# Pool projection of the first three heads moved to split float32r products, with its buffers, waits and step counts

A Trainium2 kernel in raw Bass, reviewed for correctness before it was run.

## The reference

~~~python
import jax, jax.numpy as jnp
from jax import lax
import numpy as np
D_MODEL = 1024
BATCH = 1
SEQ = 1024
DEPTH = 1
DEC_BATCH = 8
DEC_SEQ = 1
PAST_LEN = 8192
PAGE_SIZE = 128
EPS = 1e-6
POOL_GROUPS = 4
POOL_IN = D_MODEL // 2
POOL_GC = POOL_IN // POOL_GROUPS
POOL_OUT_GC = D_MODEL // POOL_GROUPS
POOL_WINDOWS = (2, 4, 8, 16)
POOL_HIST = max(POOL_WINDOWS) - 1
RET_HEADS = 4
RET_DK = D_MODEL // 8
RET_DV = D_MODEL // RET_HEADS
RET_CHUNK = 128
ROPE_BASE = 10000.0
N_GROUPS = 4
EXPERTS_PER_GROUP = 8
N_EXPERTS = N_GROUPS * EXPERTS_PER_GROUP
TOP_K_EXPERT = 2
D_EXPERT = D_MODEL // 4
MOE_BLOCK = 128
QK_W = RET_HEADS * RET_DK
V_W = RET_HEADS * RET_DV
IN_SPLITS = (POOL_IN, POOL_IN + QK_W, POOL_IN + 2 * QK_W, POOL_IN + 2 * QK_W + V_W, POOL_IN + 2 * QK_W + V_W + D_MODEL)
IN_WIDTH = POOL_IN + 2 * QK_W + V_W + 2 * D_MODEL
kernel_name = 'hybrid_pool_retention_hmoe_step'
def rmsnorm(x, g):
    xf = x.astype(jnp.float32)
    inv = lax.rsqrt(jnp.mean(xf * xf, axis=-1, keepdims=True) + EPS)
    return (xf * inv * g.astype(jnp.float32)).astype(x.dtype)
def rotary(x, pos):
    half = x.shape[-1] // 2
    freqs = ROPE_BASE ** (-jnp.arange(half, dtype=jnp.float32) / half)
    ang = pos[:, None] * freqs[None, :]
    cos = jnp.cos(ang)[None, :, None, :]
    sin = jnp.sin(ang)[None, :, None, :]
    x1, x2 = x[..., :half], x[..., half:]
    return jnp.concatenate([x1 * cos - x2 * sin, x1 * sin + x2 * cos], axis=-1)
def pool_mixer(u, hist, hist_valid, w_pool, pool_scale):
    B, L, _ = u.shape
    full = jnp.concatenate([hist.astype(u.dtype), u], axis=1)
    valid = jnp.concatenate([hist_valid.astype(jnp.float32), jnp.ones((L,), jnp.float32)])
    cs = jnp.pad(jnp.cumsum(full.astype(jnp.float32), axis=1), ((0, 0), (1, 0), (0, 0)))
    cv = jnp.pad(jnp.cumsum(valid), (1, 0))
    hi = POOL_HIST + 1
    groups = []
    for g, w in enumerate(POOL_WINDOWS):
        sl = slice(g * POOL_GC, (g + 1) * POOL_GC)
        s = cs[:, hi:hi + L, sl] - cs[:, hi - w:hi - w + L, sl]
        n = cv[hi:hi + L] - cv[hi - w:hi - w + L]
        groups.append(s / n[None, :, None] - u[:, :, sl].astype(jnp.float32))
    pooled = jnp.stack(groups, axis=2)
    out = jnp.einsum('blgc,gcd->blgd', pooled, w_pool.astype(jnp.float32)).reshape(B, L, D_MODEL)
    out = out * pool_scale.astype(jnp.float32)
    new_hist = full[:, -POOL_HIST:]
    return out, new_hist
def retention(q, k, v, s0):
    B, L, H, _ = q.shape
    C = RET_CHUNK if L % RET_CHUNK == 0 else L
    n = L // C
    log_g = jnp.log(1.0 - jnp.exp2(-5.0 - jnp.arange(H, dtype=jnp.float32)))
    i = jnp.arange(C, dtype=jnp.float32)
    diff = i[:, None] - i[None, :]
    dmask = jnp.where(diff >= 0, jnp.exp(jnp.maximum(diff, 0.0)[None] * log_g[:, None, None]), 0.0)
    xi = jnp.exp((i[:, None] + 1.0) * log_g[None, :])
    zeta = jnp.exp((C - 1.0 - i)[:, None] * log_g[None, :])
    g_chunk = jnp.exp(C * log_g)
    def to_chunks(a):
        return jnp.moveaxis(a.reshape((B, n, C) + a.shape[2:]), 1, 0)
    def step(s, qkv):
        qc, kc, vc = qkv
        scores = jnp.einsum('bihk,bjhk->bhij', qc, kc) * dmask[None]
        o = (jnp.einsum('bhij,bjhv->bihv', scores, vc)
             + jnp.einsum('bihk,bhkv->bihv', qc, s) * xi[None, :, :, None])
        s = g_chunk[None, :, None, None] * s + jnp.einsum('bjhk,bjhv->bhkv', kc * zeta[None, :, :, None], vc)
        return s, o
    s_new, o = lax.scan(step, s0, (to_chunks(q), to_chunks(k), to_chunks(v)))
    o = jnp.moveaxis(o, 0, 1).reshape(B, L, H, v.shape[-1])
    return o, s_new
def head_group_norm(o, gain):
    B, L, H, DV = o.shape
    mu = jnp.mean(o, axis=-1, keepdims=True)
    var = jnp.mean(jnp.square(o - mu), axis=-1, keepdims=True)
    o = (o - mu) * lax.rsqrt(var + EPS)
    return o.reshape(B, L, H * DV) * gain.astype(jnp.float32)
def hier_moe(h, w_grp, w_exp, w1, w3, w2):
    T, D = h.shape
    logits_g = jnp.einsum('td,dg->tg', h, w_grp).astype(jnp.float32)
    p_grp = jax.nn.softmax(logits_g, axis=-1)
    g_idx = jnp.argmax(logits_g, axis=-1)
    p_g = jnp.take_along_axis(p_grp, g_idx[:, None], axis=1)[:, 0]
    logits_e = jnp.einsum('td,dge->tge', h, w_exp).astype(jnp.float32)
    le = jnp.take_along_axis(logits_e, g_idx[:, None, None], axis=1)[:, 0]
    top_v, top_i = lax.top_k(le, TOP_K_EXPERT)
    p_e = jax.nn.softmax(top_v, axis=-1)
    expert = g_idx[:, None] * EXPERTS_PER_GROUP + top_i
    weight = p_g[:, None] * p_e
    A = T * TOP_K_EXPERT
    a_exp = expert.reshape(A).astype(jnp.int32)
    a_w = weight.reshape(A)
    a_tok = jnp.repeat(jnp.arange(T, dtype=jnp.int32), TOP_K_EXPERT)
    order = jnp.argsort(a_exp)
    s_exp, s_tok, s_w = a_exp[order], a_tok[order], a_w[order]
    counts = jnp.bincount(a_exp, length=N_EXPERTS)
    padded = ((counts + MOE_BLOCK - 1) // MOE_BLOCK) * MOE_BLOCK
    pad_end = jnp.cumsum(padded)
    pad_start = pad_end - padded
    start = jnp.cumsum(counts) - counts
    slot = pad_start[s_exp] + (jnp.arange(A, dtype=jnp.int32) - start[s_exp])
    n_blocks = -(-A // MOE_BLOCK) + N_EXPERTS
    n_slots = n_blocks * MOE_BLOCK
    slot_tok = jnp.zeros((n_slots,), jnp.int32).at[slot].set(s_tok)
    slot_w = jnp.zeros((n_slots,), jnp.float32).at[slot].set(s_w)
    block_exp = jnp.minimum(jnp.searchsorted(pad_end, jnp.arange(n_blocks) * MOE_BLOCK, side='right'), N_EXPERTS - 1)
    def run_block(args):
        tok, w, e = args
        xb = h[tok]
        a = jax.nn.silu(xb @ w1[e]) * (xb @ w3[e])
        return ((a @ w2[e]).astype(jnp.float32) * w[:, None]).astype(h.dtype)
    out_blocks = lax.map(run_block, (slot_tok.reshape(n_blocks, MOE_BLOCK), slot_w.reshape(n_blocks, MOE_BLOCK), block_exp))
    return jax.ops.segment_sum(out_blocks.reshape(n_slots, D), slot_tok, num_segments=T)
def layer(x, pool_hist, pool_valid, ret_state, pos0, g_mix, w_in, w_pool, pool_scale, ret_gn, w_out, g_ffn, w_grp, w_exp, w1, w3, w2):
    B, L, _ = x.shape
    h = rmsnorm(x, g_mix)
    z = h @ w_in
    u, q, k, v, ga, gb = jnp.split(z, IN_SPLITS, axis=-1)
    pool_out, new_hist = pool_mixer(u, pool_hist, pool_valid, w_pool, pool_scale)
    pos = (pos0 + jnp.arange(L)).astype(jnp.float32)
    qf = rotary(q.astype(jnp.float32).reshape(B, L, RET_HEADS, RET_DK), pos)
    kf = rotary(k.astype(jnp.float32).reshape(B, L, RET_HEADS, RET_DK), pos) * (RET_DK ** -0.5)
    vf = v.astype(jnp.float32).reshape(B, L, RET_HEADS, RET_DV)
    ret, s_new = retention(qf, kf, vf, ret_state.astype(jnp.float32))
    ret_out = head_group_norm(ret, ret_gn)
    mixed = (jax.nn.sigmoid(ga.astype(jnp.float32)) * pool_out
             + jax.nn.sigmoid(gb.astype(jnp.float32)) * ret_out).astype(x.dtype)
    x = x + mixed @ w_out
    h2 = rmsnorm(x, g_ffn).reshape(B * L, D_MODEL)
    x = x + hier_moe(h2, w_grp, w_exp, w1, w3, w2).reshape(B, L, D_MODEL)
    return x, new_hist, s_new
def setup_inputs(seed: int = 0) -> dict:
    key = jax.random.key(seed)
    ks = jax.random.split(key, 18)
    def nrm(k, shape, scale):
        return jax.random.normal(k, shape, jnp.float32) * scale
    return {
        'x_prompt': nrm(ks[0], (BATCH, SEQ, D_MODEL), 1.0),
        'x_sample': nrm(ks[1], (DEC_BATCH, DEC_SEQ, D_MODEL), 1.0),
        'state_pool': nrm(ks[2], (DEPTH, DEC_BATCH, POOL_HIST, POOL_IN), 1.0),
        'state_ret': nrm(ks[3], (DEPTH, DEC_BATCH, RET_HEADS, RET_DK, RET_DV), 0.5),
        'g_mix': 1.0 + nrm(ks[4], (DEPTH, D_MODEL), 0.05),
        'w_in': nrm(ks[5], (DEPTH, D_MODEL, IN_WIDTH), D_MODEL ** -0.5),
        'w_pool': nrm(ks[6], (DEPTH, POOL_GROUPS, POOL_GC, POOL_OUT_GC), POOL_GC ** -0.5),
        'pool_scale': 1.0 + nrm(ks[7], (DEPTH, D_MODEL), 0.1),
        'ret_gn': 1.0 + nrm(ks[8], (DEPTH, D_MODEL), 0.05),
        'w_out': nrm(ks[9], (DEPTH, D_MODEL, D_MODEL), D_MODEL ** -0.5),
        'g_ffn': 1.0 + nrm(ks[10], (DEPTH, D_MODEL), 0.05),
        'w_grp': nrm(ks[11], (DEPTH, D_MODEL, N_GROUPS), D_MODEL ** -0.5),
        'w_exp': nrm(ks[12], (DEPTH, D_MODEL, N_GROUPS, EXPERTS_PER_GROUP), D_MODEL ** -0.5),
        'w1': nrm(ks[13], (DEPTH, N_EXPERTS, D_MODEL, D_EXPERT), D_MODEL ** -0.5),
        'w3': nrm(ks[14], (DEPTH, N_EXPERTS, D_MODEL, D_EXPERT), D_MODEL ** -0.5),
        'w2': nrm(ks[15], (DEPTH, N_EXPERTS, D_EXPERT, D_MODEL), D_EXPERT ** -0.5),
        'g_final': 1.0 + nrm(ks[16], (D_MODEL,), 0.05),
    }
def reference(x_prompt, x_sample, state_pool, state_ret, g_mix, w_in, w_pool, pool_scale, ret_gn, w_out, g_ffn, w_grp, w_exp, w1, w3, w2, g_final):
    bp = x_prompt.shape[0]
    yp, ys = x_prompt, x_sample
    pool_p, ret_p, pool_s, ret_s = [], [], [], []
    for l in range(DEPTH):
        params = (g_mix[l], w_in[l], w_pool[l], pool_scale[l], ret_gn[l], w_out[l], g_ffn[l], w_grp[l], w_exp[l], w1[l], w3[l], w2[l])
        yp, hp, sp = layer(yp, jnp.zeros((bp, POOL_HIST, POOL_IN), yp.dtype), jnp.zeros((POOL_HIST,), jnp.float32),
                           jnp.zeros((bp, RET_HEADS, RET_DK, RET_DV), jnp.float32), 0, *params)
        ys, hs, ss = layer(ys, state_pool[l], jnp.ones((POOL_HIST,), jnp.float32), state_ret[l], PAST_LEN, *params)
        pool_p.append(hp)
        ret_p.append(sp)
        pool_s.append(hs)
        ret_s.append(ss)
    y_prompt = rmsnorm(yp, g_final)
    y_sample = rmsnorm(ys, g_final)
    new_pool_prompt = jnp.stack(pool_p, axis=0)
    new_ret_prompt = jnp.stack(ret_p, axis=0)
    new_pool_sample = jnp.stack(pool_s, axis=0)
    new_ret_sample = jnp.stack(ret_s, axis=0)
    return (y_prompt, y_sample, new_pool_prompt, new_ret_prompt, new_pool_sample, new_ret_sample)
_drawn_inputs = setup_inputs
def setup_inputs(seed=0):
    import zlib
    import numpy as np
    out = dict(_drawn_inputs(seed))
    spreads = {}
    factors = {}
    for name, (base, spread) in spreads.items():
        noise = np.random.default_rng([zlib.crc32(name.encode()), seed]).standard_normal(out[name].shape)
        drawn = base * np.exp(spread * noise) if base else spread * noise
        out[name] = __import__('jax').numpy.asarray(drawn.astype(out[name].dtype))
    for name, factor in factors.items():
        out[name] = (out[name] * factor).astype(out[name].dtype)
    return out
~~~

## The kernel before

This version passed the check below.

Parts that the change does not touch are left out, as marked.

~~~python
from contextlib import ExitStack
import numpy as np
import concourse.bass as bass
from concourse import mybir
F32 = mybir.dt.float32
F32R = mybir.dt.float32r
BF16 = mybir.dt.bfloat16
I32 = mybir.dt.int32
U32 = mybir.dt.uint32
ALU = mybir.AluOpType
ACT = mybir.ActivationFunctionType
AX = mybir.AxisListType.X
P = 128
D = 1024
KT = D // P
SEQ, NB, NTOK = 1024, 8, 1032
NT = 9
CH = SEQ // P
TC = NTOK // 3
H = 4
DV = 256
EPS = 1e-6
HIST = 15
SPAN = HIST + SEQ + 16 * NB
LAST = NTOK - P
Q3 = 96
NE, EPG, FE = 32, 8, 256
SPILL = 16
HELD = 3
NBLK = NE + SPILL
SLOTS = 4
MAGIC = float(0x5F3759DF)
PAST = 8192
HCW = 2 * P + 16 + 8
HSTEP = 20
HS = 120 + HSTEP * KT
# ... lines 37 to 77 left out
IDENT, BEFORE, ONES, PLACE = 0, P, 2 * P, 3 * P
REV = 4 * P
THR = REV + 8
PAIR = THR + 8
LIVE = PAIR + 2 * NT
TILE = LIVE + 2 * NT
QMASK = TILE + 2 * NT
KMASK = QMASK + NB * 32
IOTA = KMASK + NB
MISC = IOTA + SPILL + 4
# ... lines 88 to 96 left out
class Steps:
    def __init__(self, eng, sem, carrier=None):
        self.eng, self.sem, self.carrier, self.base, self.n = eng, sem, carrier, 0, 0
    def do(self, ins):
        ins.then_inc(self.sem, 1)
        self.n += 1
        self.eng.wait_ge(self.sem, self.base + self.n)
        if self.carrier is not None:
            self.eng.sem_inc(self.carrier, 1)
    def round_(self, start, index, per):
        self.base, self.n = start + index * per, 0
def newton_rsqrt(steps, eng, half, y, t, rounds=3):
# ... lines 109 to 114 left out
NEWTON = 5
# ... lines 116 to 124 left out
def step_kernel(nc, x_prompt, x_sample, state_pool, state_ret, g_mix, w_in, w_pool, pool_scale, ret_gn,
# ... lines 126 to 131 left out
    mixed_d = nc.dram_tensor("mixed_d", [NTOK, D], F32).ap()
    h2_d = nc.dram_tensor("h2_d", [NTOK, D], F32).ap()
    sum_d = nc.dram_tensor("sum_d", [NTOK, D], F32).ap()
    with ExitStack() as ctx:
        def sem(name):
            return ctx.enter_context(nc.semaphore(name))
        banks = [ctx.enter_context(nc.psum_tensor(f"bank{i}", [P, 512], F32)) for i in range(8)]
        base = -(-nc.sbuf_base // 32) * 32
        size = (nc.sbuf_top - base) // 32 * 32
        ctx.enter_context(nc.sbuf_tensor("arena", [P, size // 4], F32))
# ... lines 142 to 170 left out
        wp = rb.place("wp", [P, DV], F32)
        wp_raw = nc.alloc_sbuf_tensor_at("wp_raw", [P, DV], F32, offset=rb.where["qx0"])
        hs = rb.place("hs", [P, HS], F32R)
        ps_b = rb.place("ps_b", [P, DV], F32)
        vb = [rb.place(f"v{i}", [P, DV], F32) for i in range(2)]
        sg = [rb.place(f"sg{i}", [P, 2 * DV], F32) for i in range(2)]
        sgn = [t[:, DV:2 * DV] for t in sg]
        kz = [rb.place(f"kz{i}", [P, P], F32) for i in range(2)]
        scm = [rb.place(f"scm{i}", [P, P], F32) for i in range(2)]
        onorm = rb.place("onorm", [P, DV], F32)
        pgate = rb.place("pgate", [P, DV], F32)
        mixed = [rb.place(f"mixed{i}", [P, DV], F32) for i in range(2)]
        uout = rb.place("uout", [P, 2, P], F32)
        qm = rb.place("qm", [P, NB, 32], F32)
        ps32 = rb.place("ps32", [P, 32], F32)
        hist = nc.alloc_sbuf_tensor_at("hist", [P, P], F32, offset=rb.where["scm1"])
        kblk = nc.alloc_sbuf_tensor_at("kblk", [P, NB, P], F32R, offset=rb.where["line2"])
        kw = nc.alloc_sbuf_tensor_at("kw", [P, P], F32, offset=rb.where["line2"])
        ks = nc.alloc_sbuf_tensor_at("ks", [P, P], F32R, offset=rb.where["kz0"])
        vs = nc.alloc_sbuf_tensor_at("vs", [P, DV], F32R, offset=rb.where["v0"])
        rot = nc.alloc_sbuf_tensor_at("rot", [P, TC], F32, offset=rb.where["line2"])
        rh = Region(nc, at_hT, 2 * KT * NTOK * 4)
        x2 = rh.place("x2", [P, NT, D], F32)
        at_rest = rh.at
        mT = [[rh.place(f"mT_{n}{i}", [P, KT, P], F32R) for n in ("hi", "lo")] for i in range(2)]
        mi = [nc.alloc_sbuf_tensor_at("mixed_in0", [P, D], F32, offset=at_raw),
              rh.place("mixed_in1", [P, D], F32)]
        rw = Region(nc, at_W, 2 * 3 * KT * (P + DV) * 4)
        wo = [[rw.place(f"wo_{n}{k}", [P, D], F32R) for n in ("hi", "lo")] for k in range(KT)]
        rc = Region(nc, at_small, whole.end - at_small)
        xr = [rc.place(f"x_again{i}", [P, D], F32) for i in range(2)]
# ... lines 202 to 282 left out
        SS, MS, RS = 0, 9, 18
        HX, TX = 27, 36
        STAT, MEAN, VAR, GUESS, HALF, TMP, NOW, GCOL, EPSC, GFCOL = 48, 54, 55, 56, 57, 58, 60, 72, 80, 84
        LOGIT, TABLE, TOTAL = 0, 128, 320
        GROUP = 3 * P
        FIRST = [(j, tc) for tc in range(3) for j in range(3)]
# ... lines 289 to 345 left out
        S = {**by_pe, **by_act, **by_dve, **by_pool, **by_sp}
# ... lines 347 to 352 left out
        def after(n):
            return max(n, 0) + 1 if isinstance(n, int) else n + 1
        def carried(eng, who):
            eng.sem_inc(carrier[who], 1)
        block = ctx.enter_context(nc.Block())
# ... lines 358 to 380 left out
        FIRST_PIECES = [*range(6), *range(14, 18), *range(6, 14)]
# ... lines 382 to 421 left out
        ROUND = 2 * SLOTS
        ROUNDS = (NE - 1) // ROUND
# ... lines 424 to 437 left out
        MAIN_USES = [len(range(s, NE, SLOTS)) for s in range(SLOTS)]
        UPS, DOWNS = KT // 2, 2
# ... lines 440 to 444 left out
        SUMS = [16 * len(range(i, NE - HELD, 2)) for i in range(2)]
# ... lines 446 to 471 left out
        ORDER = list(range(CH)) + [CH]
# ... lines 473 to 476 left out
        NORM_GROUPS = ((0, 2), (2, 4), (4, 6), (6, 8), (8, 9))
        TAIL = [step for g, (a, b) in enumerate(NORM_GROUPS)
# ... lines 479 to 481 left out
        def load_mixed(sp, t):
# ... lines 483 to 486 left out
            if t == CH:
                sp.dma_start(mi[s][0:NB, :], mixed_d[SEQ:NTOK, :]).then_inc(mi_in[s], 16)
            else:
                sp.dma_start(mi[s][:, :], mixed_d[t * P:(t + 1) * P, :]).then_inc(mi_in[s], 16)
# ... lines 491 to 500 left out
        def first_loads_c(sp, i):
            if i == 0:
                sp.wait_ge(S["qk_ev"], after(6 * H))
                sp.wait_ge(S["pool_ready"], after(H))
                load_wout_rest(sp, range(3, 5))
                sp.wait_ge(S["w_lo"], after(WOUT0 + 6))
# ... lines 507 to 936 left out
        def stage_c_dve(dve, front, finish_samples, finish_samples_rest):
# ... lines 938 to 1109 left out
            def down_low(b, slot, q):
                dve.wait_ge(S["down_hi"], after(DOWNS * b + q + 1))
                whole_w, hi, lo = down_piece(b, slot, q)
                dve.tensor_tensor(lo, whole_w, hi, ALU.subtract).then_inc(S["down_lo"], 1)
            def x_low(b, s2):
                for n in range(2):
                    dve.wait_ge(S["xT_hi_ev"], after(2 * b + n + 1))
                    hi, lo = (t[:, 4 * n:4 * n + 4, :].rearrange("p k n -> p (k n)") for t in xT[s2])
                    dve.tensor_tensor(lo, banks[n][:, :], hi, ALU.subtract).then_inc(S["xT_lo_ev"], 1)
            def gate(b, s2):
                dve.wait_ge(S["sig2_done"], after(b + 1))
# ... lines 1121 to 1123 left out
            def a_low(b, s2):
                dve.wait_ge(S["aT_hi_ev"], after(b + 1))
                hi, lo = (t[:, :, :].rearrange("p i n -> p (i n)") for t in aT[s2])
                dve.tensor_tensor(lo, banks[4][:, 0:2 * P], hi, ALU.subtract).then_inc(S["aT_lo_ev"], 1)
            def step_m(b, s, g):
                if is_end(b):
# ... lines 1130 to 1160 left out
            def whole_rows():
                for b in range(NE - HELD, NE):
# ... lines 1163 to 1168 left out
                    for n in range(2):
                        dve.wait_ge(S["down_used"], after(4 * b + 2 * n + 2))
                        half = slice(n * 512, (n + 1) * 512)
                        ins = dve.scalar_tensor_tensor(out=rows[:, half], in0=down_bank(b, n),
                                                       scalar=slot_w[:, b:b + 1], in1=rows[:, half],
                                                       op0=ALU.mult, op1=ALU.add)
                    ins.then_inc(S["z_done"], 1)
            def rows_of_held():
                e = [expert_of(b % ROUND, ROUNDS) for b in range(NE - HELD, NE)]
# ... lines 1178 to 1192 left out
            def own_rows():
                dve.wait_ge(z_out, 16 * HELD)
                for b in range(NE - HELD, NE):
# ... lines 1196 to 1199 left out
                    for n in range(2):
                        half = slice(n * 512, (n + 1) * 512)
                        ins = dve.tensor_scalar(rows[:, half], down_bank(b, n), slot_w[:, b:b + 1], None, ALU.mult)
                    ins.then_inc(S["z_done"], 1)
            def spill_list():
                own_rows()
# ... lines 1206 to 1273 left out
        def stage_c_pool(pool):
            last_row = pool.alloc_register("last_row")
            pool.reg_mov(last_row, NTOK - 1)
            for t in range(NT):
                s = t % 2
                pool.wait_ge(S["h2_done"], after(t + 1))
                if t == 2:
# ... lines 1281 to 1283 left out
                    pool.indirect_dma_start(
                        out=junk_f[:, :], out_offset=None, in_=x_p,
                        in_offset=bass.IndirectOffsetOnAxis(ap=no_row[:, :], axis=0),
                        bounds_check=SEQ - 1, oob_is_err=False).then_inc(x2_out, 16)
                if t == CH:
                    pool.dma_start(h2_d[SEQ:NTOK, :], h2[s][0:NB, :]).then_inc(h2_out[s], 16)
                    pool.dma_start(sum_d[SEQ:NTOK, :], x2[0:NB, t, :]).then_inc(x2_out, 16)
                else:
                    pool.dma_start(h2_d[t * P:(t + 1) * P, :], h2[s][:, :]).then_inc(h2_out[s], 16)
# ... lines 1293 to 1297 left out
            def gather(b, slot, used, index):
# ... lines 1299 to 1311 left out
                pool.indirect_dma_start(
                    out=xg[slot][:, :], out_offset=None, in_=h2_d,
                    in_offset=bass.IndirectOffsetOnAxis(ap=index, axis=0),
                    bounds_check=last_row, oob_is_err=False).then_inc(xg_in[slot], 16)
            def scatter(b, s, g, index):
                s2 = s % 2
# ... lines 1318 to 1326 left out
                pool.indirect_dma_start(
                    out=sum_d, out_offset=bass.IndirectOffsetOnAxis(ap=index, axis=0),
                    in_=yb[s2][:, :], in_offset=None,
                    bounds_check=last_row, oob_is_err=False, compute_op=ALU.add).then_inc(sum_out[s2], 16)
            def step_m(b, s, g):
                gather(b, s % SLOTS, uses(s, g), icol[s][:, :])
# ... lines 1333 to 1341 left out
            for b in range(NE - HELD, NE):
                pool.wait_ge(xg_in[b % SLOTS], 16 * MAIN_USES[b % SLOTS])
                pool.wait_ge(S["xt2_mm"], after(2 * b + 2))
                pool.indirect_dma_start(out=xg[b % SLOTS][:, :], out_offset=None, in_=sum_d,
                                        in_offset=indexed(idx_tok[:, b:b + 1]),
                                        bounds_check=last_row, oob_is_err=False).then_inc(xg_in[b % SLOTS], 16)
            for i, b in enumerate(range(NE - HELD, NE)):
                pool.wait_ge(S["z_done"], after(i + 1))
                pool.indirect_dma_start(out=mixed_d, out_offset=indexed(idx_tok[:, b:b + 1]),
                                        in_=xg[b % SLOTS][:, :], in_offset=None,
                                        bounds_check=last_row, oob_is_err=False).then_inc(z_out, 16)
            def more(b, i):
                pool.wait_ge(S["xt2_mm"], after(2 * b))
# ... lines 1355 to 1361 left out
            def spill_sums():
                pool.wait_ge(S["z_done"], after(2 * HELD))
                for b in range(NE - HELD, NE):
                    pool.indirect_dma_start(out=xg[b % SLOTS][:, :], out_offset=None, in_=sum_d,
                                            in_offset=indexed(idx_tok[:, b:b + 1]), bounds_check=last_row,
                                            oob_is_err=False, compute_op=ALU.add).then_inc(z_out, 16)
                pool.wait_ge(z_out, 32 * HELD)
                for b in range(NE - HELD, NE):
                    pool.indirect_dma_start(out=mixed_d, out_offset=indexed(idx_tok[:, b:b + 1]),
                                            in_=xg[b % SLOTS][:, :], in_offset=None,
                                            bounds_check=last_row, oob_is_err=False).then_inc(z_out, 16)
                pool.wait_ge(z_out, 48 * HELD)
                pool.sem_inc(S["parts_ready"], 1)
# ... lines 1375 to 1377 left out
            for n, t in enumerate(ORDER):
# ... lines 1379 to 1382 left out
                pool.indirect_dma_start(out=fin[r, t, :], out_offset=None, in_=mixed_d,
                                        in_offset=indexed(row_held[r, t:t + 1]),
                                        bounds_check=last_row, oob_is_err=False).then_inc(landed, 16)
        @block.sync
        def _(sp):
# ... lines 1388 to 1400 left out
            first_tile(sp, 7)
            sp.dma_start(xall[0:P - NB, CH, :], x_p[LAST:SEQ, :]).then_inc(rows_in[CH], 16)
            sp.dma_start(xall[P - NB:P, CH, :], x_s).then_inc(rows_in[CH], 16)
            sp.dma_start(cs[:, :, :], c_cs).then_inc(turns_in, 16)
# ... lines 1405 to 1410 left out
            sp.dma_start(gn_b[:, :], ret_gn[0:1, :].to_broadcast([P, D])).then_inc(gains_in, 16)
            sp.dma_start(pool_s[0, :, 0:HIST - 1, :], state_pool[0, :, 1:HIST, :]).then_inc(fixed_out, 16)
            def states(d, h, g):
                return d[0, 2 * g:2 * g + 2, bass.ds(h, 1)].rearrange("b a d v -> d (b a) v")
# ... lines 1415 to 1418 left out
            def load_states(h, g):
                if g >= 2:
                    sp.wait_ge(S["so_mm"], after(4 * h + g - 1))
                    carried(sp, "sp")
                    sp.wait_ge(ss_out[g % 2], 32 * h + 16)
# ... lines 1424 to 1435 left out
                load_states(h, 2)
                load_states(h, 3)
                between(3)
                store_states(h, 2)
                store_states(h, 3)
                for s, v in ((ss_out[0], 32), (ss_out[1], 32), (st_out, 16), (u_out, 32)):
                    sp.wait_ge(s, v * h + v)
                    carried(sp, "sp")
                sp.sem_inc(S["head_stored"], 1)
            def pool_loads(h, first):
                if not first:
                    sp.wait_ge(S["o_mm"], after(8 * h))
                    carried(sp, "sp")
                    sp.wait_ge(S["wp_ready"], after(h))
                    carried(sp, "sp")
                sp.dma_start(hist[0:NB * HIST, :], state_pool[0].rearrange("b r c -> (b r) c")
                             [:, bass.ds(h * P, P)]).then_inc(misc_in, 16)
                sp.dma_start(wp_raw[:, :], w_pool[0, bass.ds(h, 1)].rearrange("a c d -> (a c) d"))\
                    .then_inc(misc_in, 16)
                sp.dma_start(ps_b[:, :], pool_scale[0:1, bass.ds(h * DV, DV)].to_broadcast([P, DV]))\
                    .then_inc(misc_in, 16)
            def head(h, first, last):
                if first:
                    pool_loads(h, True)
                else:
                    def pieces(i):
                        for q in range(6 + 3 * i, 9 + 3 * i):
                            load_piece(sp, q, h, 18 * h + q)
                        if i == 2:
                            pool_loads(h, False)
                    tail(h - 1, pieces)
# ... lines 1467 to 1472 left out
                if not first:
                    sp.wait_ge(S["so_mm"], after(4 * h))
                    carried(sp, "sp")
                for g in range(2):
                    load_states(h, g)
                sp.wait_ge(S["ut_ev"], after(h + 1))
                carried(sp, "sp")
                sp.dma_start(pool_p[0, 0, :, bass.ds(h * P, P)], uout[P - HIST:P, 0, :]).then_inc(u_out, 16)
                sp.dma_start(pool_s[0, :, HIST - 1:HIST, bass.ds(h * P, P)].rearrange("b a c -> (b a) c"),
                             uout[15:P:16, 1, :]).then_inc(u_out, 16)
# ... lines 1483 to 1508 left out
        def _(act):
# ... lines 1510 to 1556 left out
                    for q in range(6, 10):
                        round_piece(act, q, 0, q)
            def head(h, first, last):
                act.wait_ge(S["v_mm"], after(9 * h))
                for n in range(3):
                    if first:
                        between_u(n)
                        act.wait_ge(S["uqk_mm"], after(3 * n + 1))
                    else:
                        if n != 1:
                            for q in range(6, 9) if n == 0 else range(9, 12):
                                round_piece(act, q, h, None)
                        act.wait_ge(S["uqk_mm"], after(9 * h + n + 1))
                    if n == 0:
                        act.wait_ge(S["pool_ready"], after(h))
                        act.wait_ge(S["ut_mm"], after(h))
                    bank = banks[n % 2]
                    if n < 2:
                        act.activation(line[0][:, HIST + n * TC:HIST + (n + 1) * TC], bank[:, 0:TC], ACT.Copy)\
                            .then_inc(S["u_ev"], 1)
                    else:
                        act.activation(line[0][:, HIST + 2 * TC:HIST + SEQ], bank[:, 0:TC - NB], ACT.Copy)
                        act.activation(line[0][:, HIST + SEQ + HIST:SPAN:16], bank[:, TC - NB:TC], ACT.Copy)\
                            .then_inc(S["u_ev"], 1)
                for q in range(10, 14) if first else range(12, 18):
                    round_piece(act, q, h, None)
                act.wait_ge(S["ht_mm"], after(h + 1))
                tail = line[0][:, HIST + SEQ:SPAN].rearrange("p (b s) -> p b s", s=16)
                act.activation(tail[:, :, 0:HIST], banks[4][:, 0:NB * HIST].rearrange("p (b s) -> p b s", b=NB),
                               ACT.Copy).then_inc(S["hist_ev"], 1)
                act.wait_ge(S["ut_mm"], after(h + 1))
                act.wait_ge(S["head_stored"], after(h))
                act.activation(uout[:, :, :], banks[5][:, 0:2 * P].rearrange("p (a n) -> p a n", a=2), ACT.Copy)\
                    .then_inc(S["ut_ev"], 1)
                act.wait_ge(S["now_ready"], after(h + 1))
                for c in range(NT):
# ... lines 1593 to 1610 left out
                    if c < 2:
                        act.wait_ge(S["so_mm"], after(4 * h))
                    else:
                        act.wait_ge(S["kv_mm"], after(8 * h + c - 1))
# ... lines 1615 to 1619 left out
                    else:
                        act.activation(vs[64:P, :], banks[2][64:P, 0:DV], ACT.Copy)
                        act.activation(vs[32:64, :], banks[2][64:Q3, 0:DV], ACT.Copy).then_inc(S["v_ev"], 1)
                        if last:
                            high_mixed(act, 0)
                        act.wait_ge(S["gates_sum"], after(h + 1))
                        act.activation(sg[0][Q3:P, :], sg[0][Q3:P, :], ACT.Sigmoid).then_inc(S["sig_done"], 1)
            head(0, True, False)
            with act.Fori(1, H - 1) as h:
                head(h, False, False)
            head(H - 1, False, True)
            stage_c_act(act)
        def sample_bank(h):
            return banks[7 if isinstance(h, int) and h == H - 1 else 6]
        @block.tensor
        def _(pe):
# ... lines 1636 to 1655 left out
            def attend_samples(h, n):
# ... lines 1657 to 1662 left out
                def read(g):
                    pe.wait_ge(S["s_upd"], after(4 * h + g + 1))
                    for i in range(2):
                        b = 2 * g + i
                        mm = pe.matmul(sample_bank(h)[quarter(i), 0:DV], qm[:, b, :], sst[g % 2][:, i, :],
                                       start=(g == 0), stop=(g == NB // 2 - 1))
                    mm.then_inc(S["so_mm"], 1)
                if n == 1:
                    pe.wait_ge(S["kblk_done"], after(h + 1))
                    pe.wait_ge(S["v_ev"], after(9 * h + 9))
                    grow(0)
                    grow(1)
                elif 3 <= n <= 6:
                    if n == 3:
                        if h == H - 1:
                            pe.wait_ge(S["state_new"], after(8 * H))
                        else:
                            pe.wait_ge(S["o_used"], after(9 * h + 8))
                        pe.matmul(sample_bank(h)[Q3:P, DV:2 * DV], ps32[:, :], wp[:, :], start=True, stop=True)
                    read(n - 3)
                    if n <= 4:
                        grow(n - 1)
            def first_products():
                for i, (j, tc) in enumerate(FIRST):
                    if i == 0:
                        idle_first(6)
                        h_over(0, range(0, 6))
                        h_over(0, range(6, KT))
                    elif i in (2, 5):
                        h_over(1 if i == 2 else 2, range(0, 6))
                    elif i in (3, 6):
                        h_over(1 if i == 3 else 2, range(6, KT))
                    if i == 0:
                        pe.wait_ge(S["g_col"], after(1))
# ... lines 1697 to 1708 left out
                    if i == 6:
                        pe.wait_ge(misc_in, 48)
                        pe.transpose(banks[4][:, 0:NB * HIST], hist[0:NB * HIST, :],
                                     ident[0:NB * HIST, 0:NB * HIST]).then_inc(S["ht_mm"], 1)
            def head(h, first):
                if first:
                    first_products()
                for n in range(9 if not first else 0):
# ... lines 1717 to 1731 left out
                    if n == 7:
                        pe.wait_ge(misc_in, 48 * h + 48)
                        pe.wait_ge(S["kz_ev"], after(9 * h))
                        pe.transpose(banks[4][:, 0:NB * HIST], hist[0:NB * HIST, :],
                                     ident[0:NB * HIST, 0:NB * HIST]).then_inc(S["ht_mm"], 1)
                pe.wait_ge(S["hist_ev"], after(h + 1))
                pe.wait_ge(S["u_ev"], after(3 * h + 3))
                pe.wait_ge(S["scm_done"], after(8 * h))
                pe.transpose(banks[5][:, 0:P], line[0][:, HIST + SEQ - P:HIST + SEQ], ident)
                pe.transpose(banks[5][:, P:2 * P], line[0][:, HIST + SEQ:SPAN], ident).then_inc(S["ut_mm"], 1)
                def before(c):
                    pe.wait_ge(S["kz_ev"], after(9 * h + c))
# ... lines 1744 to 1778 left out
                    at = c * P
                    gates = gates[:, :].rearrange("p (a n) -> p a n", a=2)
                    for k in ks:
                        x = [t[:, k, at:at + P] for t in hT]
                        for xi, wi in ((0, 0), (0, 1), (1, 0)):
                            first, last = k == 0 and xi + wi == 0, k == KT - 1 and xi == 1
                            g = pe.matmul(gates, x[xi], wvg[wi][:, 1:3, k, :], start=first, stop=last)
                            m = pe.matmul(v[:, 0:DV], x[xi], wvg[wi][:, 0, k, :], start=first, stop=last)
                    if ks[-1] == KT - 1:
                        g.then_inc(S["g_mm"], 1)
                        m.then_inc(S["v_mm"], 1)
                def attend(c):
                    s = c % 2
                    pe.wait_ge(S["o_used"], after(9 * h + c))
                    pe.wait_ge(S["pool_ready"], after(h + 1))
                    pe.matmul(banks[6][:, DV:2 * DV], line[1][:, HIST + c * P:HIST + (c + 1) * P], wp[:, :],
                              start=True, stop=True)
                    pe.wait_ge(S["scm_done"], after(8 * h + c + 1))
                    pe.wait_ge(S["v_ev"], after(9 * h + c + 1))
                    o = pe.matmul(banks[6][:, 0:DV], scm[s][:, :], vb[s][:, :], start=True, stop=(c == 0))
                    if c > 0:
                        pe.wait_ge(S["qx_done"], after(7 * h + c))
                        pe.wait_ge(S["state_new"], after(8 * h + c))
                        o = pe.matmul(banks[6][:, 0:DV], qx[s][:, :], state[:, :], start=False, stop=True)
                    o.then_inc(S["o_mm"], 1)
                    pe.wait_ge(S["kz_ev"], after(9 * h + c + 1))
                    pe.wait_ge(S["state_new"], after(8 * h + c))
                    pe.matmul(banks[7][:, 0:DV], kz[s][:, :], vb[s][:, :], start=True, stop=True)\
                        .then_inc(S["kv_mm"], 1)
                for c in range(NT):
                    if c == 0:
                        project(0)
# ... lines 1811 to 1825 left out
            stage_c_pe(pe, lambda n: attend_samples(H - 1, n))
        def low_piece(dve, q, first=False):
            _, (hi, lo), (k, w) = piece(q, 0)
            src = first_raw(q) if first else raw[q % 3]
            dve.tensor_tensor(lo, src[:, :].rearrange("p (k n) -> p k n", k=k), hi, ALU.subtract)\
                .then_inc(S["w_lo"], 1)
        def low_in_place(dve, q):
            j, k = (q - 6) // 4, 2 * ((q - 6) % 4)
            dve.tensor_tensor(wvg[1][:, j, k:k + 2, :], wvg_raw[:, j, k:k + 2, :], wvg[0][:, j, k:k + 2, :],
                              ALU.subtract).then_inc(S["w_lo"], 1)
        @block.vector
        def _(dve):
# ... lines 1838 to 1852 left out
            def low_group(g, ks):
                at = group_cols(g)
                for k in ks:
                    dve.wait_ge(S["h_hi"], after(KT * g + k + 1))
                    dve.scalar_tensor_tensor(out=hT[1][:, k, at], in0=turned(g, k)[:, 0:at.stop - at.start],
                                             scalar=small[:, GCOL + k:GCOL + k + 1], in1=hT[0][:, k, at],
                                             op0=ALU.mult, op1=ALU.subtract).then_inc(S["h_lo"], 1)
            def low_first(q):
                dve.wait_ge(S["w_hi"], after(first_at(q) + 1))
# ... lines 1862 to 1883 left out
            def between_qk(n):
                if n == 1:
                    low_group(1, range(4, KT))
                elif n == 2:
                    normalise(6, 9, 5)
                    for q in range(14, 18):
                        low_first(q)
                    low_group(2, range(0, 3))
                elif n == 3:
                    low_group(2, range(3, KT))
                    dve.wait_ge(S["h_lo"], after(3 * KT))
                    dve.tensor_copy(sample_cols(1), hT[1][:, :, SEQ:NTOK])
                elif n > 3:
                    for q in (range(6, 12), range(12, 14))[n - 4]:
                        low_first(q)
            per_head, per_tail = 106, 7 + NEWTON
            def finish(h, c):
                r = slice(0 if c < CH else Q3, P)
                s = c % 2
                if c < CH:
                    dve.wait_ge(S["o_mm"], after(8 * h + c + 1))
                else:
                    dve.wait_ge(S["so_mm"], after(4 * h + 4))
                dve.wait_ge(S["sig_done"], after(9 * h + c + 1))
                dve.wait_ge(S["sum_done"], after(9 * h + c))
                bank = banks[6] if c < CH else sample_bank(h)
                o = bank[r, 0:DV]
                if c == CH:
                    steps.do(dve.tensor_copy(onorm[r, :], bank[64:Q3, 0:DV]))
                    carried(dve, "dve")
                    steps.do(dve.tensor_tensor(onorm[r, :], o, onorm[r, :], ALU.add))
# ... lines 1915 to 1924 left out
            def finish_rest(h, c):
# ... lines 1926 to 1931 left out
                dve.tensor_scalar(onorm[r, :], o, small[r, MEAN:MEAN + 1], small[r, GUESS:GUESS + 1],
                                  ALU.subtract, ALU.mult).then_inc(S["o_used"], 1)
                dve.wait_ge(S["o_used"], after(9 * h + c + 1))
                dve.wait_ge(S["sgn_done"], after(9 * h + c + 1))
# ... lines 1936 to 1943 left out
            def head(h, first, last):
# ... lines 1945 to 1975 left out
                    if first:
                        continue
                    if n in (3, 4):
                        update(h - 1, n - 1)
                    elif n == 5:
                        lows(3)
                    elif n == 6:
                        finish(h - 1, CH)
                        now_columns()
                    elif n == 7:
                        finish_rest(h - 1, CH)
                if first:
                    dve.wait_ge(heads_in, 32)
                    now_columns()
                dve.wait_ge(misc_in, 48 * h + 48)
                dve.tensor_tensor(wp[:, :], wp_raw[:, :], ps_b[:, :], ALU.mult).then_inc(S["wp_ready"], 1)
                def scores(c):
                    dve.wait_ge(S["sc_mm"], after(8 * h + c + 1))
                    if c > 1:
                        dve.wait_ge(S["o_mm"], after(8 * h + c - 1))
                    dve.tensor_tensor(scm[c % 2][:, :], banks[5][:, 0:P], head_tab(h, 0, P), ALU.mult)\
                        .then_inc(S["scm_done"], 1)
                    if c > 0:
                        dve.tensor_tensor(qx[c % 2][:, :], qT[:, c * P:(c + 1) * P], head_tab(h, P, P), ALU.mult)\
                            .then_inc(S["qx_done"], 1)
                def pool_means():
                    dve.wait_ge(S["u_ev"], after(3 * h + 3))
                    dve.wait_ge(S["hist_ev"], after(h + 1))
                    u, a, b = line[0], line[1], line[2]
                    steps.do(dve.tensor_tensor(a[:, 1:SPAN], u[:, 1:SPAN], u[:, 0:SPAN - 1], ALU.add))
                    for level, (src, dst, lo, gap) in enumerate(((a, b, 3, 2), (b, a, 7, 4), (a, b, 15, 8))):
                        steps.do(dve.scalar_tensor_tensor(
                            out=dst[:, lo:SPAN], in0=src[:, lo - gap:SPAN - gap], scalar=head_col(4 + level),
                            in1=src[:, lo:SPAN], op0=ALU.mult, op1=ALU.add))
                    steps.do(dve.tensor_tensor(b[:, HIST:HIST + 16], b[:, HIST:HIST + 16],
                                               head_tab(h, 2 * P, 16), ALU.mult))
                    steps.do(dve.scalar_tensor_tensor(
                        out=a[:, HIST:SPAN], in0=b[:, HIST:SPAN], scalar=head_col(3), in1=u[:, HIST:SPAN],
                        op0=ALU.mult, op1=ALU.subtract))
                    dve.tensor_copy(ps32[:, 24:32], a[:, HIST + SEQ + HIST:SPAN:16]).then_inc(S["pool_ready"], 1)
                def sample_queries():
                    dve.tensor_tensor(qm[:, :, :], qT[:, SEQ:NTOK].unsqueeze(2).to_broadcast([P, NB, 32]),
                                      misc[:, QMASK:QMASK + NB * 32].rearrange("p (b j) -> p b j", b=NB), ALU.mult)
                def grow_state(c):
                    dve.wait_ge(S["kv_mm"], after(8 * h + c + 1))
                    if c == 0:
                        dve.wait_ge(S["head_stored"], after(h))
                        ins = dve.tensor_copy(state[:, :], banks[7][:, 0:DV])
                    else:
                        dve.wait_ge(S["state_new"], after(8 * h + c))
                        ins = dve.scalar_tensor_tensor(out=state[:, :], in0=state[:, :], scalar=head_col(1),
                                                       in1=banks[7][:, 0:DV], op0=ALU.mult, op1=ALU.add)
                    ins.then_inc(S["state_new"], 1)
                for c in range(NT):
                    if c == 0:
# ... lines 2031 to 2054 left out
                        steps.do(dve.tensor_copy(sg[0][Q3:P, :], banks[1][64:Q3, :]))
                        dve.tensor_tensor(sg[0][Q3:P, :], sg[0][Q3:P, :], banks[1][Q3:P, :], ALU.add)\
                            .then_inc(S["gates_sum"], 1)
                    if c > 0:
                        grow_state(c - 1)
                        if c == CH and last:
                            sample_queries()
                            update(h, 0)
                            update(h, 1)
                            low_wout_rest(dve, 0)
                            low_wout_rest(dve, 1)
                        finish(h, c - 1)
                        finish_rest(h, c - 1)
                        if c == CH and not last:
                            sample_queries()
                assert steps.n == per_head, steps.n
            head(0, True, False)
            for h in range(1, H - 1):
                head(h, False, False)
            head(H - 1, False, True)
            steps.round_(before_heads - per_tail, H, per_head)
            low_wout_rest(dve, 2)
            low_wout_rest(dve, 3)
            update(H - 1, 2)
            update(H - 1, 3)
            stage_c_dve(dve, front, lambda: finish(H - 1, CH), lambda: finish_rest(H - 1, CH))
        @block.gpsimd
        def _(pool):
            pool.dma_start(misc[:, 0:P], c_misc[:, 0:P]).then_inc(const_in, 16)
            pool.dma_start(gmix[0:KT, :], g_mix[0].rearrange("(k p) -> k p", p=P)).then_inc(const_in, 16)
            begin(pool, by_pool)
            pool.wait_ge(gains_in, 16)
            def head(h):
                for c in range(NT + 1):
                    if c < NT:
                        s = c % 2
# ... lines 2091 to 2117 left out
_INS = ['x_prompt', 'x_sample', 'state_pool', 'state_ret', 'g_mix', 'w_in', 'w_pool', 'pool_scale', 'ret_gn',
        'w_out', 'g_ffn', 'w_grp', 'w_exp', 'w1', 'w3', 'w2', 'g_final']
_OUTS = [(1, SEQ, D), (NB, 1, D), (1, 1, HIST, 512), (1, 1, H, P, DV), (1, NB, HIST, 512), (1, NB, H, P, DV)]
def kernel(**inputs):
# ... lines 2122 to 2131 left out
    for name, a in arrays.items():
        args.append(nc.dram_tensor(name, a.shape, _mybir.dt.from_np(a.dtype), kind="ExternalInput").ap())
    for i, shape in enumerate(_OUTS):
        args.append(nc.dram_tensor(f"out_{i}_dram", shape, _mybir.dt.float32, kind="ExternalOutput").ap())
# ... lines 2136 to 2139 left out
~~~

## The change

The pooled-mean projection is a plain fp32 matmul of `line[1]` with `wp` for every token tile. The change splits both operands into float32r high and low parts for every head but the last and forms the product with the existing `three` helper. It needs no new SBUF: the halves lie over `line0`, `line1`, `wp` and `ps_b`. Extra waits guard the longer lives of those buffers, and the DVE step count per head grows by three, except in the last head, which keeps the fp32 path.

~~~diff
--- before.py
+++ after.py
@@ -182,8 +182,12 @@
         mixed = [rb.place(f"mixed{i}", [P, DV], F32) for i in range(2)]
         uout = rb.place("uout", [P, 2, P], F32)
         qm = rb.place("qm", [P, NB, 32], F32)
         ps32 = rb.place("ps32", [P, 32], F32)
+        line_hi, line_lo = (nc.alloc_sbuf_tensor_at(f"line_{n}", [P, SPAN + 1], F32R, offset=rb.where[at])
+                            for n, at in (("hi", "line0"), ("lo", "line1")))
+        wp_hi, wp_lo = (nc.alloc_sbuf_tensor_at(f"wp_{n}", [P, DV], F32R, offset=rb.where[at])
+                        for n, at in (("hi", "wp"), ("lo", "ps_b")))
         hist = nc.alloc_sbuf_tensor_at("hist", [P, P], F32, offset=rb.where["scm1"])
         kblk = nc.alloc_sbuf_tensor_at("kblk", [P, NB, P], F32R, offset=rb.where["line2"])
         kw = nc.alloc_sbuf_tensor_at("kw", [P, P], F32, offset=rb.where["line2"])
         ks = nc.alloc_sbuf_tensor_at("ks", [P, P], F32R, offset=rb.where["kz0"])
@@ -1447,8 +1451,10 @@
                     sp.wait_ge(S["o_mm"], after(8 * h))
                     carried(sp, "sp")
                     sp.wait_ge(S["wp_ready"], after(h))
                     carried(sp, "sp")
+                    sp.wait_ge(S["so_mm"], after(4 * h - 3))
+                    carried(sp, "sp")
                 sp.dma_start(hist[0:NB * HIST, :], state_pool[0].rearrange("b r c -> (b r) c")
                              [:, bass.ds(h * P, P)]).then_inc(misc_in, 16)
                 sp.dma_start(wp_raw[:, :], w_pool[0, bass.ds(h, 1)].rearrange("a c d -> (a c) d"))\
                     .then_inc(misc_in, 16)
@@ -1568,8 +1574,9 @@
                                 round_piece(act, q, h, None)
                         act.wait_ge(S["uqk_mm"], after(9 * h + n + 1))
                     if n == 0:
                         act.wait_ge(S["pool_ready"], after(h))
+                        act.wait_ge(S["o_mm"], after(8 * h))
                         act.wait_ge(S["ut_mm"], after(h))
                     bank = banks[n % 2]
                     if n < 2:
                         act.activation(line[0][:, HIST + n * TC:HIST + (n + 1) * TC], bank[:, 0:TC], ACT.Copy)\
@@ -1677,9 +1684,12 @@
                         if h == H - 1:
                             pe.wait_ge(S["state_new"], after(8 * H))
                         else:
                             pe.wait_ge(S["o_used"], after(9 * h + 8))
-                        pe.matmul(sample_bank(h)[Q3:P, DV:2 * DV], ps32[:, :], wp[:, :], start=True, stop=True)
+                        pooled = sample_bank(h)[Q3:P, DV:2 * DV]
+                        pe.matmul(pooled, ps32[:, :], wp[:, :], start=True, stop=h == H - 1)
+                        if h < H - 1:
+                            pe.matmul(pooled, ps32[:, :], ps_b[:, :], start=False, stop=True)
                     read(n - 3)
                     if n <= 4:
                         grow(n - 1)
             def first_products():
@@ -1790,10 +1800,14 @@
                 def attend(c):
                     s = c % 2
                     pe.wait_ge(S["o_used"], after(9 * h + c))
                     pe.wait_ge(S["pool_ready"], after(h + 1))
-                    pe.matmul(banks[6][:, DV:2 * DV], line[1][:, HIST + c * P:HIST + (c + 1) * P], wp[:, :],
-                              start=True, stop=True)
+                    at = slice(HIST + c * P, HIST + (c + 1) * P)
+                    if h == H - 1:
+                        pe.matmul(banks[6][:, DV:2 * DV], line[1][:, at], wp[:, :], start=True, stop=True)
+                    else:
+                        three(pe, banks[6][:, DV:2 * DV], [line_hi[:, at], line_lo[:, at]],
+                              [wp_hi[:, :], wp_lo[:, :]], True, True)
                     pe.wait_ge(S["scm_done"], after(8 * h + c + 1))
                     pe.wait_ge(S["v_ev"], after(9 * h + c + 1))
                     o = pe.matmul(banks[6][:, 0:DV], scm[s][:, :], vb[s][:, :], start=True, stop=(c == 0))
                     if c > 0:
@@ -1895,9 +1909,10 @@
                     dve.tensor_copy(sample_cols(1), hT[1][:, :, SEQ:NTOK])
                 elif n > 3:
                     for q in (range(6, 12), range(12, 14))[n - 4]:
                         low_first(q)
-            per_head, per_tail = 106, 7 + NEWTON
+            HALVES = 3
+            per_head, per_tail = 109, 7 + NEWTON
             def finish(h, c):
                 r = slice(0 if c < CH else Q3, P)
                 s = c % 2
                 if c < CH:
@@ -1987,9 +2002,14 @@
                 if first:
                     dve.wait_ge(heads_in, 32)
                     now_columns()
                 dve.wait_ge(misc_in, 48 * h + 48)
-                dve.tensor_tensor(wp[:, :], wp_raw[:, :], ps_b[:, :], ALU.mult).then_inc(S["wp_ready"], 1)
+                if last:
+                    dve.tensor_tensor(wp[:, :], wp_raw[:, :], ps_b[:, :], ALU.mult).then_inc(S["wp_ready"], 1)
+                else:
+                    steps.do(dve.tensor_tensor(ps_b[:, :], wp_raw[:, :], ps_b[:, :], ALU.mult))
+                    steps.do(dve.tensor_copy(wp_hi[:, :], ps_b[:, :]))
+                    dve.tensor_tensor(wp_lo[:, :], ps_b[:, :], wp_hi[:, :], ALU.subtract).then_inc(S["wp_ready"], 1)
                 def scores(c):
                     dve.wait_ge(S["sc_mm"], after(8 * h + c + 1))
                     if c > 1:
                         dve.wait_ge(S["o_mm"], after(8 * h + c - 1))
@@ -2011,9 +2031,17 @@
                                                head_tab(h, 2 * P, 16), ALU.mult))
                     steps.do(dve.scalar_tensor_tensor(
                         out=a[:, HIST:SPAN], in0=b[:, HIST:SPAN], scalar=head_col(3), in1=u[:, HIST:SPAN],
                         op0=ALU.mult, op1=ALU.subtract))
-                    dve.tensor_copy(ps32[:, 24:32], a[:, HIST + SEQ + HIST:SPAN:16]).then_inc(S["pool_ready"], 1)
+                    ins = dve.tensor_copy(ps32[:, 24:32], a[:, HIST + SEQ + HIST:SPAN:16])
+                    if last:
+                        ins.then_inc(S["pool_ready"], 1)
+                def pool_halves():
+                    at = slice(HIST, HIST + SEQ)
+                    dve.wait_ge(S["ut_mm"], after(h + 1))
+                    steps.do(dve.tensor_copy(line_hi[:, at], line[1][:, at]))
+                    dve.tensor_tensor(line_lo[:, at], line[1][:, at], line_hi[:, at], ALU.subtract)\
+                        .then_inc(S["pool_ready"], 1)
                 def sample_queries():
                     dve.tensor_tensor(qm[:, :, :], qT[:, SEQ:NTOK].unsqueeze(2).to_broadcast([P, NB, 32]),
                                       misc[:, QMASK:QMASK + NB * 32].rearrange("p (b j) -> p b j", b=NB), ALU.mult)
                 def grow_state(c):
@@ -2066,14 +2094,16 @@
                         finish(h, c - 1)
                         finish_rest(h, c - 1)
                         if c == CH and not last:
                             sample_queries()
-                assert steps.n == per_head, steps.n
+                    if c == 0 and not last:
+                        pool_halves()
+                assert steps.n == per_head - HALVES * last, steps.n
             head(0, True, False)
             for h in range(1, H - 1):
                 head(h, False, False)
             head(H - 1, False, True)
-            steps.round_(before_heads - per_tail, H, per_head)
+            steps.round_(before_heads - per_tail - HALVES, H, per_head)
             low_wout_rest(dve, 2)
             low_wout_rest(dve, 3)
             update(H - 1, 2)
             update(H - 1, 3)
~~~

## The check

The check is the build for the chip, then a run in the instruction-level simulator with its race detector on. The run must end, and the outputs must be finite and agree with the reference within bounds. The ways it can end:

A. it passes
B. a data race: two accesses to the same memory (SBUF, PSUM or DRAM) that nothing orders, a PSUM bank conflict among them
C. a semaphore race: a wait that different increments can meet, or an increment or clear that is not ordered with a wait and can change what the wait sees
D. deadlock or hang: instructions wait on each other for ever, whether the build finds the cycle, the simulator stops, or the run times out
E. NaN or inf turns up in an output or on the way
F. wrong values: finite, but they differ from the reference by more than the check allows
G. a read of memory that was never written or still holds another tile's data, or an access out of bounds
H. the build refuses the kernel: no space, an operand or instruction that the hardware rules do not allow, or a check of the builder such as low-precision accumulation
I. the chip stops the program with an error

## The review, before the run

**`line0` (u, then `line_hi`).**
- ACT writes u. PE transposes it, and DVE reads it in `pool_means`.
- `pool_halves` overwrites it only after `dve.wait_ge(S["ut_mm"], after(h + 1))`. The earlier waits on `u_ev` and `hist_ev` cover ACT's writes.
- PE then reads `line_hi` in `attend(0..7)`. The next head's ACT write now waits for `S["o_mm"], after(8 * h)`.
- Each pooled product precedes that tile's `o_mm` increment on PE, so all eight reads are covered. PE issues those attends before the product behind `uqk_mm` 9h+1, so this wait adds no cycle.
- Only columns 15..1038 are overwritten. The zero prefix survives.

**`line1` (a, then `line_lo` in place).**
- The low part is an elementwise update on identical addresses, after a waited step that produced `line_hi`.
- The sample columns copied into `ps32` lie above column 1039 and are not touched.
- The next head's `pool_means` follows `finish(h, 7)`, which waits for `o_mm` 8h+8.

**`wp` and `ps_b`.**
- The product goes into `ps_b`, is rounded into `wp_hi`, and the remainder returns to `ps_b`. The two RAW hazards are closed by `steps.do`. The Trainium skill's VectorE performance-modes page says program order alone is not enough there.
- PE reads both halves after `pool_ready`, which a later DVE instruction raises.
- `ps_b` is now read late, by the sample projection at n == 3 of the next head. The reload waits for `so_mm`, `after(4 * h - 3)`, which is 4(h-1)+1. That is the first `read(0)`, issued after the pooled matmuls.
- DVE rewrites `wp` after `finish(h - 1, CH)`, which waits for all four `so_mm` increments.

**Deadlock.**
- The new SP wait has the same value that `load_states(h - 1, 2)` waits for in the same tail. `read(0)` needs only state pair 0, which is loaded earlier. Piece loads 12..14 are issued before `pool_loads`.
- `pool_ready` now rises at the end of c == 0. `grow_state(0)` and `finish(h, 0)` come at c == 1, so DVE does not visibly wait for `attend(0)` before raising it. The hidden part of c == 0 could hold a lookahead wait, but nothing shown suggests one.

**Counts.**
- The new steps are the scale product, the `wp_hi` copy and the `line_hi` copy: 3, so 106 becomes 109.
- The last head ends at 106. The next base is `before_heads - per_tail - 3 + 4*109`, which equals `before_heads - per_tail + 3*109 + 106`.
- `pool_ready` still rises once per head, on the `ps32` copy in the last head and on the low half otherwise. `wp_ready` also stays at one per head.

**PSUM.**
- The sample projection is `ps32 @ wp_hi + ps32 @ wp_lo`: the first matmul starts and the second accumulates, with nothing between them.
- `read(0)` starts later in the same bank. By the skill's PSUM page a start clears written-bits, not data, so the finished pooled columns remain.
- The three float32r products likewise finish before the `o` group starts in bank 6.

**Numerics and types.** hi·hi, hi·lo and lo·hi match the split used elsewhere, and only lo·lo is dropped. The F32R views are written as F32R before the matmuls read them. All 1024 columns of each half are written. The slice starts at column 15, which is 4-byte aligned but odd for a float32r operand. The skill's SBUF page asks only for element alignment.

**Least trusted place.** `if h == H - 1` in PE's `attend` must be decided in Python. DVE unrolls its heads, but PE's head loop is not shown. If a runtime loop covered the last head and took the other branch, PE would read `line_hi` and `wp_lo` where DVE wrote only the fp32 forms. The older unguarded `if h == H - 1` in `attend_samples` already worked, and the new `h < H - 1` sits beside it. That favours integer h on PE, although `sample_bank` still guards with `isinstance`.

Chances: A 68%, B 8%, C 1%, D 5%, E 1%, F 10%, G 1%, H 5%, I 1%.

Forecast: A.

## The result

The version read memory that it had not written, or went out of bounds.

~~~text
RuntimeError: Attempt to read data for sbuf tensor wp_81 (id: 39) accessed memory that's potentially conflicting with
  - wp_hi_102 (line 188, 
~~~

## The repair

A later version passed the same check. Against the failing version:

~~~diff
--- before.py
+++ after.py
@@ -1680,21 +1680,23 @@
                     grow(0)
                     grow(1)
                 elif 3 <= n <= 6:
                     if n == 3:
                         if h == H - 1:
                             pe.wait_ge(S["state_new"], after(8 * H))
                         else:
                             pe.wait_ge(S["o_used"], after(9 * h + 8))
                         pooled = sample_bank(h)[Q3:P, DV:2 * DV]
-                        pe.matmul(pooled, ps32[:, :], wp[:, :], start=True, stop=h == H - 1)
-                        if h < H - 1:
-                            pe.matmul(pooled, ps32[:, :], ps_b[:, :], start=False, stop=True)
+                        if h == H - 1:
+                            pe.matmul(pooled, ps32[:, :], wp[:, :], start=True, stop=True)
+                        else:
+                            pe.matmul(pooled, ps32[:, :], wp_hi[:, :].bitcast(F32), start=True, stop=False)
+                            pe.matmul(pooled, ps32[:, :], wp_lo[:, :].bitcast(F32), start=False, stop=True)
                     read(n - 3)
                     if n <= 4:
                         grow(n - 1)
             def first_products():
                 for i, (j, tc) in enumerate(FIRST):
                     if i == 0:
                         idle_first(6)
                         h_over(0, range(0, 6))
                         h_over(0, range(6, KT))
~~~

## Why

The change gives `wp` and `ps_b`, among others, a second name. `wp_hi` is an F32R tensor allocated at `rb.where["wp"]`, and `wp_lo` is one at `rb.where["ps_b"]`. Both have the shape `[P, DV]` of the F32 tensors beneath them.

In every head but the last, DVE fills these bytes in three steps:

- `steps.do(dve.tensor_tensor(ps_b[:, :], wp_raw[:, :], ps_b[:, :], ALU.mult))` leaves the product under `ps_b`.
- `steps.do(dve.tensor_copy(wp_hi[:, :], ps_b[:, :]))` makes `wp_hi` the last writer of the bytes of `wp`.
- `dve.tensor_tensor(wp_lo[:, :], ps_b[:, :], wp_hi[:, :], ALU.subtract)` makes `wp_lo` the last writer of the bytes of `ps_b`.

The tile projection in `attend` reads through the new names, `[wp_hi[:, :], wp_lo[:, :]]`. The sample projection in `attend_samples` keeps the old ones: `pe.matmul(pooled, ps32[:, :], wp[:, :], start=True, stop=h == H - 1)`, then `ps_b[:, :]`.

The simulator refuses such a matmul read of bytes that belong to another tensor, whatever their contents. The message fits this: a read of `wp_81` met memory "potentially conflicting with" `wp_hi_102`. The reads of `wp` shown are this one and the fp32 branch of `attend`, which runs only for the last head. There DVE writes the product straight into `wp`, so the name matches again.

The failing read is therefore the sample projection of one of the first three heads. In loop order head 0 comes first, but the message as printed names no head and no read line. The matmul on `wp` precedes the one on `ps_b`, so `wp` is the tensor reported. The `ps_b` read has the same defect and would presumably be refused next (not run).

Missing synchronisation is not the cause. The repair adds no wait and moves no semaphore, yet it passes.

Two operands of the repair do the work: `wp_hi[:, :].bitcast(F32)` replaces `wp[:, :]`, and `wp_lo[:, :].bitcast(F32)` replaces `ps_b[:, :]`. Each read now goes through the tensor that last wrote the bytes. `.bitcast(F32)` keeps both operands as fp32 beside the fp32 `ps32`. Whether the read would pass without the cast was not run.

The rest of the repair is a rearrangement. The last head still runs one matmul on `wp` with start and stop set. The other heads still run a starting matmul and an accumulating one that stops.

Because offset, shape and element size agree, the operand bytes are the same before and after. The repair corrects the name of the read for the checker and does not change the arithmetic.

The later version passed with everything else unchanged from the failing one. So the new waits on `so_mm` and `o_mm`, the 109-step count, `pool_halves`, the `line_hi`/`line_lo` overlay and the `three` product have no part in this failure. The runs do not show whether replacing only one of the two operands would have been enough.

## On a chip

Only the checker appears to object. By the code, `wp` and `wp_hi`, and likewise `ps_b` and `wp_lo`, share offset, shape and 4-byte elements, so the matmul would fetch the same bytes under either name, and the repair adds no ordering. No run on a chip is shown.

## The review in hindsight

The miss is in the PSUM paragraph: "The sample projection is `ps32 @ wp_hi + ps32 @ wp_lo`". The changed code says `wp[:, :]` and `ps_b[:, :]`. The review replaced the names in the code with the values the bytes hold, and so assumed that an old name may read what a view wrote.

The same slip stands behind "The F32R views are written as F32R before the matmuls read them". That checks reads through the views only. It never checks reads through the old names after a write through the views.

Listing the last writer's name beside each reader's name would have shown the fault before any run. For the first three heads, `dve.tensor_copy(wp_hi[:, :], ps_b[:, :])` writes the bytes and `pe.matmul(pooled, ps32[:, :], wp[:, :], ...)` reads them. The simulator refuses such a matmul read of bytes that belong to another tensor, so this pair deserved more than the 1% given to G.

The place named as least trusted, `if h == H - 1` in `attend`, was sound: the repair leaves it alone and uses a test of the same kind in `attend_samples`. The version with the repair also passes with the waits, step counts and lifetimes the review worked through.

## What to carry to other kernels

When a change lays a second tensor over an existing buffer, search for every read of the old name and compare it with the name through which the bytes were last written. Equal offset, shape and element size do not satisfy a simulator that tracks ownership by tensor; a plain matmul's read must go through the writer's tensor, with a bitcast where the same bytes are to be read as another dtype. Look first at secondary readers outside the main path, such as a sample or tail branch, which can keep the old name after the main path has moved.
